# A change to a kernel

A Trainium2 kernel in raw Bass. Each change is traced through the code before it is run; then its result is given, and at the end why.

## The inputs

From the reference program:

~~~python
D_MODEL = 1024
BATCH = 1
SEQ = 256
DEPTH = 2
N_A_LAYERS = DEPTH // 2
N_B_LAYERS = DEPTH - N_A_LAYERS
N_DENSE_LAYERS = (DEPTH + 1) // 2
N_MOE_LAYERS = DEPTH // 2
A_HEADS = 8
A_HEAD_DIM = D_MODEL // A_HEADS
A_WIDTH = A_HEADS * A_HEAD_DIM
A_CHUNK = 32
B_HEADS = 16
B_KV_HEADS = 4
B_GROUP = B_HEADS // B_KV_HEADS
B_HEAD_DIM = D_MODEL // B_HEADS
CMP_BLOCK = 32
CMP_STRIDE = 16
CMP_HIDDEN = 256
SEL_BLOCK = 32
N_SELECT = 8
WINDOW = 512
Q_BLOCK = 64
N_BRANCH = 3
D_FF = 2816
N_EXPERTS = 8
TOP_K = 2
D_FF_EXPERT = 3584
NORM_EPS = 1e-6
SEL_BIG = 1e9
TINY = 1e-30
kernel_name = "yoco_hgrn2_nsa_moe_trunk"
_drawn_inputs = setup_inputs
def setup_inputs(seed: int = 0) -> dict:
    key = jax.random.key(seed)
    ks = jax.random.split(key, 25)
    dh = B_HEAD_DIM
    kv_cols = 6 * B_KV_HEADS * dh
    nsa_cols = B_HEADS * dh + N_BRANCH * B_HEADS
    return {
        "x": _normal(ks[0], (BATCH, SEQ, D_MODEL), 1.0),
        "norm_mix": 1.0 + _normal(ks[1], (DEPTH, D_MODEL), 0.02),
        "norm_ffn": 1.0 + _normal(ks[2], (DEPTH, D_MODEL), 0.02),
        "hgrn_w_in": _normal(ks[3], (N_A_LAYERS, D_MODEL, 4 * A_WIDTH), D_MODEL ** -0.5),
        "hgrn_w_out": _normal(ks[4], (N_A_LAYERS, A_WIDTH, D_MODEL), A_WIDTH ** -0.5),
        "hgrn_g_norm": 1.0 + _normal(ks[5], (N_A_LAYERS, A_HEAD_DIM), 0.02),
        "hgrn_lb_logits": _normal(ks[6], (N_A_LAYERS, A_WIDTH), 0.5),
        "kv_norm": 1.0 + _normal(ks[7], (D_MODEL,), 0.02),
        "kv_w": _normal(ks[8], (D_MODEL, kv_cols), D_MODEL ** -0.5),
        "cmp_pos_k": _normal(ks[9], (CMP_BLOCK, dh), 0.1),
        "cmp_w1_k": _normal(ks[10], (CMP_BLOCK * dh, CMP_HIDDEN), (CMP_BLOCK * dh) ** -0.5),
        "cmp_w2_k": _normal(ks[11], (CMP_HIDDEN, dh), CMP_HIDDEN ** -0.5),
        "cmp_pos_v": _normal(ks[12], (CMP_BLOCK, dh), 0.1),
        "cmp_w1_v": _normal(ks[13], (CMP_BLOCK * dh, CMP_HIDDEN), (CMP_BLOCK * dh) ** -0.5),
        "cmp_w2_v": _normal(ks[14], (CMP_HIDDEN, dh), CMP_HIDDEN ** -0.5),
        "k_norm": 1.0 + _normal(ks[15], (N_BRANCH, dh), 0.02),
        "nsa_w_in": _normal(ks[16], (N_B_LAYERS, D_MODEL, nsa_cols), D_MODEL ** -0.5),
        "nsa_w_out": _normal(ks[17], (N_B_LAYERS, B_HEADS * dh, D_MODEL), (B_HEADS * dh) ** -0.5),
        "nsa_q_norm": 1.0 + _normal(ks[18], (N_B_LAYERS, dh), 0.02),
        "ffn_w_gu": _normal(ks[19], (N_DENSE_LAYERS, D_MODEL, 2 * D_FF), D_MODEL ** -0.5),
        "ffn_w_down": _normal(ks[20], (N_DENSE_LAYERS, D_FF, D_MODEL), D_FF ** -0.5),
        "moe_router": _normal(ks[21], (N_MOE_LAYERS, D_MODEL, N_EXPERTS), D_MODEL ** -0.5),
        "moe_w_gu": _normal(ks[22], (N_MOE_LAYERS, N_EXPERTS, D_MODEL, 2 * D_FF_EXPERT), D_MODEL ** -0.5),
        "moe_w_down": _normal(ks[23], (N_MOE_LAYERS, N_EXPERTS, D_FF_EXPERT, D_MODEL), D_FF_EXPERT ** -0.5),
    }
def setup_inputs(seed=0):
    import zlib
    import numpy as np
    out = dict(_drawn_inputs(seed))
    spreads = {}
    factors = {'hgrn_g_norm': 3.165,
     'kv_norm': 5.166,
     'cmp_pos_k': 5.886,
     'k_norm': 4.073,
     'nsa_q_norm': 8.0,
     'cmp_pos_v': 7.895}
    for name, (base, spread) in spreads.items():
        noise = np.random.default_rng([zlib.crc32(name.encode()), seed]).standard_normal(out[name].shape)
        drawn = base * np.exp(spread * noise) if base else spread * noise
        out[name] = __import__('jax').numpy.asarray(drawn.astype(out[name].dtype))
    for name, factor in factors.items():
        out[name] = (out[name] * factor).astype(out[name].dtype)
    return out
~~~

## The kernel

This version passes the check below. Parts that the changes do not touch are left out, as marked.

~~~python
from contextlib import ExitStack
import concourse.bass as bass
import numpy as np
from concourse import mybir
F32 = mybir.dt.float32
F32R = mybir.dt.float32r
BF16 = mybir.dt.bfloat16
U8 = mybir.dt.uint8
I32 = mybir.dt.int32
ALU = mybir.AluOpType
ACT = mybir.ActivationFunctionType
AX = mybir.AxisListType
P = 128
T, D = 256, 1024
TB, KD = T // P, D // P
NH_A, DH_A = 8, 128
NH, NG, GRP, DH = 16, 4, 4, 64
DA = DH + 2
FF, FFE, NE = 2816, 3584, 8
CB, CS, NCMP, CH = 32, 16, 15, 256
EPS, TINY, NEG = 1e-6, 1e-30, -1e30
SLOTS = 7
ARENA = 16384
ITEM = 4096
N_HGRN_IN, N_HGRN_OUT, N_GU, N_DOWN, N_KV, N_CMP, N_Q, N_OUT = 8, 2, 11, 6, 3, 2, 2, 2
I_HOUT = N_HGRN_IN
I_GU = I_HOUT + N_HGRN_OUT
I_DOWN = I_GU + N_GU
I_KV = I_DOWN + N_DOWN
I_CMP = I_KV + N_KV
I_Q = I_CMP + N_CMP
I_OUT = I_Q + N_Q
I_MOE = I_OUT + N_OUT
HALF, RAWS, PARTS = ITEM // 2, 7, 3
NCH = FFE // 512
PER_E = 3 * NCH
# ... lines 37 to 42 stand in the diff
QT_BANK = ((4, 5), (2, 3), (4, 5), (4, 5))
UNITS = 12
OUT_BANK = (0, 1, 4, 5)
DOWN_BANK = (6, 7, 2, 3)
ROWS = 2 * P
# ... lines 48 to 59 left out
G_MIX0, G_MIX1, G_FFN0, G_FFN1, G_KV, G_HG = 0, 8, 16, 24, 32, 40
# ... lines 61 to 70 left out
    for tb in range(TB):
# ... lines 72 to 101 left out
def trunk(nc, x, norm_mix, norm_ffn, hgrn_w_in, hgrn_w_out, hgrn_g_norm, kv_norm, kv_w,
# ... lines 103 to 105 left out
    with ExitStack() as ctx:
# ... lines 107 to 111 left out
        ring = sb("ring", [P, SLOTS, ITEM])
# ... lines 113 to 116 left out
        xT = sb("xT", [P, KD, T])
# ... lines 118 to 121 left out
        gain = sb("gain", [P, 48])
        gnar = sb("gnar", [P, 4])
        small = sb("small", [P, 512])
        at_arena = -(-nc.sbuf_base // 32) * 32
        arena = sb("arena", [P, ARENA])
        bank = ctx.enter_context(nc.psum_tensor("bank", [P, 8, 512], F32))
# ... lines 128 to 140 left out
        def over(name, shape, at):
            return nc.alloc_sbuf_tensor_at(name, shape, F32R, offset=at)
        raw = ring[:, 1:5, :].rearrange("p s n -> p (s n)")[:, 0:RAWS * HALF].rearrange("p (s n) -> p s n", s=RAWS)
        w_hi = [over(f"w_hi{n}", [P, HALF], at0 + 4 * (ITEM + (RAWS + n) * HALF)) for n in range(PARTS)]
        w_lo = [over(f"w_lo{n}", [P, HALF], at0 + 4 * (ITEM * 6 + n * HALF if n < 2 else 0)) for n in range(PARTS)]
        x_hi, x_lo = (over(f"x_{n}", [P, KD, P], at_xT + 4 * i * KD * P) for i, n in enumerate(("hi", "lo")))
        t_hi, t_lo = (over(f"t_{n}", [P, 2, 4, P], at_arena + 4 * (ARENA - 2048 + 1024 * i)) for i, n in enumerate(("hi", "lo")))
        ring_lo = [over(f"ring_lo{n}", [P, ITEM], at0 + 4 * n * ITEM) for n in range(SLOTS)]
        f_xhi, f_xlo = over("f_xhi", [P, KD, T], at_xs), over("f_xlo", [P, KD, T], at_xT)
# ... lines 150 to 155 stand in the diff
        a_x, a_ql, a_kl = A(NH_A, T), A(NH_A, T), A(NH_A, T)
        a_st = A(2, TB, 4, P)
        a_v = A(TB, D)
        a_so = xT[:, 0:4, :].rearrange("p k t -> p (k t)").rearrange("p (g j t) -> p g j t", g=2, j=4)
        a_sg = xs
        a_oT = arena[:, 4 * 2048:5 * 2048].rearrange("p (k t) -> p k t", k=KD)
        a_on = arena[:, 3 * 2048:4 * 2048].rearrange("p (b n) -> p b n", b=TB)
        a_sq = arena[:, 5 * 2048:6 * 2048].rearrange("p (b n) -> p b n", b=4)
        A = Area(2 * N_GU * T)
        f_sl = A(4, 256)
        f_hm = A(2, TB, 256)
        A = Area()
        b_xk = A(KD, T)
# ... lines 169 to 176 left out
        U = A.at
# ... lines 178 to 181 left out
        b_w2 = A(2, 2, DH)
        b_pos = A(P)
# ... lines 184 to 187 left out
        b_wg = A(KD, 48)
        b_p = b_xk.rearrange("p k t -> p (k t)").rearrange("p (u n) -> p u n", u=2)
        A = Area(U + 2 * 8 * DA + 512)
# ... lines 191 to 193 left out
        A = Area()
# ... lines 195 to 211 left out
        b_zero = arena[:, U + 4096:U + 4096 + 512]
        x_rows = nc.dram_tensor("x_rows", [NE * ROWS, D], F32, kind="Internal").ap()
        y_rows = nc.dram_tensor("y_rows", [NE * ROWS, D], F32, kind="Internal").ap()
        slot_full = [sem(f"slot_full{s}") for s in range(SLOTS)]
        q_used, q_hi, q_lo, f_x_ok, f_h_ok = (sem(n) for n in ("q_used", "q_hi", "q_lo", "f_x_ok", "f_h_ok"))
        x_in, const_in, gain_in, misc_in, wr_in = (sem(n) for n in ("x_in", "const_in", "gain_in", "misc_in", "wr_in"))
# ... lines 218 to 220 left out
        xT_ps, xT_dve, xT_act = sem("xT_ps"), sem("xT_dve"), sem("xT_act")
# ... lines 222 to 227 left out
        sg_ready, res_ps = sem("sg_ready"), sem("res_ps")
# ... lines 229 to 231 left out
        kv_ps, kv_sq, kv_ss, kv_rs, kv_norm_ok, kv_raw = (
            sem(n) for n in ("kv_ps", "kv_sq", "kv_ss", "kv_rs", "kv_norm_ok", "kv_raw"))
# ... lines 234 to 238 left out
        q_ps, q_sq, q_ss, q_rs, qa_ready, qT_ps, qT_ready = (
            sem(n) for n in ("q_ps", "q_sq", "q_ss", "q_rs", "qa_ready", "qT_ps", "qT_ready"))
# ... lines 241 to 249 left out
        zero_made, x_zero, idx_ready, P_ready, x_put, x_full, x_ps, x_hi_ok, x_lo_ok = (
            sem(n) for n in ("zero_made", "x_zero", "idx_ready", "P_ready", "x_put", "x_full", "x_ps", "x_hi_ok", "x_lo_ok"))
# ... lines 252 to 259 left out
        S_SS, S_MS, S_RS = 0, 8, 16
# ... lines 261 to 267 left out
        S_NEG = 450
# ... lines 269 to 278 left out
        def inverse(i, tb):
            at = S_SS + 3 * (2 * i + tb) + 2
# ... lines 281 to 283 left out
        def halves(v, m):
            return v.rearrange("p n t -> p (n t)").rearrange("p (b w m) -> p b w m", w=2, m=m)
        def full(i):
            return 32 * (i // SLOTS + 1)
        def quarter_used(d):
            n, a = divmod(d, 4)
            if n < N_GU:
                return (gu_ps, 2 * n + 2) if a == 3 else (q_used, 3 * n + a + 1)
            return q_used, 3 * N_GU + d - 4 * N_GU + 1
# ... lines 293 to 298 stand in the diff
            if i < I_GU:
                return res_ps, (i - I_HOUT) + 3
            if i < I_DOWN:
                return gu_ps, 2 * (i - I_GU) + 2
            if i < I_KV - 1:
                return quarter_used(4 * (i - I_GU) + 3)
# ... lines 305 to 311 stand in the diff
                return q_ps, i - I_Q + 3
            return res_ps, 8 + (i - I_OUT) + 3
        def gu_item(c, half):
            return half if c == 0 else 3 * c - 1 + half
# ... lines 316 to 330 left out
        def _(sp):
            sp.dma_start(h[:, 0, :], x[0, 0:P, :]).then_inc(x_in, 16)
            sp.dma_start(h[:, 1, :], x[0, P:T, :]).then_inc(x_in, 16)
            i = 0
            def load(parts):
                nonlocal i
                if i >= SLOTS:
                    sp.wait_ge(*left(i - SLOTS))
                for dst, src in parts:
                    sp.dma_start(dst, src).then_inc(slot_full[i % SLOTS], 16)
# ... lines 341 to 360 left out
            for c in range(N_KV):
                load(columns(kv_w, c * 512))
            for a in range(N_CMP):
                dst = slot(i).rearrange("p (j c) -> p j c", j=16)
                load([(dst[DH * kv:DH * kv + DH, :, :],
                       w1[a * 16 * DH:(a + 1) * 16 * DH, :].rearrange("(j d) c -> d j c", d=DH))
# ... lines 367 to 372 stand in the diff
            def halves_of(e, E, first, last):
                for s in range(first, last):
                    (_, kind, c), a = expert_items[s // 2], s % 2
                    if not (isinstance(E, int) and HALVES * E + s < RAWS):
                        sp.wait_ge(lo_ready, E * HALVES + (s - RAWS + 1))
                    if kind == "down":
# ... lines 379 to 383 left out
                    dst = raw[:, s % RAWS, :].rearrange("p (k c) -> p k c", c=D if kind == "down" else 512)
                    sp.dma_start(dst, src).then_inc(raw_full[s % RAWS], 16)
            def all_experts(E0):
                halves_of(0, E0, 0, RAWS)
                with sp.Fori(0, NE - 1) as e:
# ... lines 389 to 401 stand in the diff
            with sp.If(most > P):
                all_experts(NE)
                sp.wait_ge(h_ready, 13)
            for j in range(4):
                half, tb = divmod(j, 2)
                sp.wait_ge(sc_taken, j + 1)
                sp.dma_start(out[0, P * tb:P * tb + P, 512 * half:512 * half + 512],
                             h[:, tb, 512 * half:512 * half + 512]).then_inc(out_done, 16)
            sp.wait_ge(out_done, 64)
        @block.gpsimd
        def _(pool):
# ... lines 413 to 438 left out
                inverse_rms(S_O + 12 * j, 4, DH_A, oss_ready, j + 1, ors_ready)
            norm(1)
            norm(2)
            for tb in range(TB):
# ... lines 443 to 448 stand in the diff
                           b_zero.unsqueeze(1).broadcast_to([P, 2, 512])).then_inc(y_out, 16)
            for j in range(4):
                inverse_rms(S_K + 12 * j, 4, DH, kv_ss, j + 1, kv_rs)
            for n in range(4):
                inverse_rms(S_Q + 24 * n, 8, DH, q_ss, n + 1, q_rs)
                if n == 0:
                    inverse_rms(S_C, 1, DH, kc_ss, 1, kc_rs)
# ... lines 456 to 458 left out
            def stored(e, E, q):
                pool.wait_ge(y_ready, E + (2 + q))
                pool.dma_start(rows(y_rows, e, q), m_y).then_inc(y_out, 16)
# ... lines 462 to 467 left out
            def all_experts(E0, q):
                if q:
                    pool.wait_ge(x_ps, 2 * E0)
                    pool.dma_start(m_xg, rows(x_rows, 0, q)).then_inc(x_full, 16)
                with pool.Fori(0, NE - 1) as e:
                    E = e + E0
                    pool.wait_ge(x_ps, E * 2 + 2)
                    pool.dma_start(m_xg, rows(x_rows, e + 1, q)).then_inc(x_full, 16)
# ... lines 476 to 479 left out
            pool.wait_ge(x_zero, 64)
# ... lines 481 to 498 left out
        def _(act):
# ... lines 500 to 542 left out
            for n in range(9):
# ... lines 544 to 557 left out
                if n < 8:
                    act.wait_ge(proj_ready, 9 + n)
                    it, tb = divmod(n % 4, 2)
# ... lines 561 to 568 left out
            def o_turned(j):
                tb, grp = divmod(j, 2)
                act.wait_ge(oT_ps, j + 1)
                act.activation(a_oT[:, 4 * grp:4 * grp + 4, P * tb:P * tb + P],
                               bank[:, 4 + j, :].rearrange("p (k t) -> p k t", k=4),
                               ACT.Copy, scale=gain[:, G_HG:G_HG + 1]).then_inc(oT_act, 1)
# ... lines 575 to 583 left out
            def round_to(n):
                for d in range(quarters[0], min(n, N_QUART)):
                    act.wait_ge(slot_full[(I_GU + d // 4) % SLOTS], full(I_GU + d // 4))
                    if d >= F_PARTS:
                        act.wait_ge(*quarter_used(d - F_PARTS))
                    act.activation(f_whi[d % F_PARTS][:, :], quarter(d)[0], ACT.Copy).then_inc(q_hi, 1)
# ... lines 590 to 592 left out
            for j in range(4):
                tb, k0 = j // 2, 4 * (j % 2)
                act.wait_ge(xT_ps, 5 + j)
# ... lines 596 to 598 left out
                last.then_inc(f_x_ok, 1)
                if j % 2:
                    squared(1, tb, 2 * tb + 2, junk)
            for n in range(N_GU + 1):
                round_to(min(4 * n + 6, 4 * N_GU + F_PARTS))
                if n < N_GU:
                    for j in (2 * n, 2 * n + 1):
# ... lines 606 to 609 left out
                        act.activation(f_sl[:, j % 4, :], bank[:, j % 4, 0:256], ACT.Silu,
                                       scale=inverse(1, j % 2)).then_inc(sl_ready, 1)
                if n:
                    act.wait_ge(hT_ps, n)
                    act.activation(f_hhi[:, 2 * n - 2:2 * n, :].rearrange("p b t -> p (b t)"), bank[:, 4 + (n - 1) % 2, :],
                                   ACT.Copy).then_inc(f_h_ok, 1)
            round_to(N_QUART)
            def shared_turned(j, g0, dst):
                tb, k0 = j // 2, 4 * (j % 2)
                act.wait_ge(xT_ps, 9 + j)
                for k in range(k0, k0 + 4):
# ... lines 621 to 639 stand in the diff
                    act.activation(b_raw[:, tb, 0:512].rearrange("p (g v d) -> p v g d", v=2, g=NG),
                                   bank[:, KV_BANK[j], :].rearrange("p (v g d) -> p v g d", v=2, g=NG),
                                   ACT.Copy, scale=inverse(2, tb)).then_inc(kv_raw, 1)
                else:
                    if j > 2:
                        act.wait_ge(kv_ss, j - 2)
                    step(act.activation(b_v[:, it - 1, tb, :], bank[:, KV_BANK[j], 256:512], ACT.Copy,
# ... lines 647 to 652 stand in the diff
            act.wait_ge(gate_ps, 2)
            for tb in range(TB):
                act.wait_ge(neg_ok, tb + 1)
                act.activation(b_gate[:, tb, :], bank[:, 6, 64 * tb:64 * tb + 48], ACT.Exp,
                               scale=small[:, S_NEG + tb:S_NEG + tb + 1]).then_inc(gate_exp, 1)
            def q_square(n):
                act.wait_ge(q_ps, n + 1)
# ... lines 660 to 663 left out
                act.activation(b_sq[:, :], bank[:, Q_BANK[n], :], ACT.Square, scale=inverse(2, n // 2)).then_inc(q_sq, 1)
# ... lines 665 to 678 left out
            def turned_copied(u):
# ... lines 680 to 682 left out
                act.activation(b_pT[:, u % 2, 4:8, :], bank[:, 5, :].rearrange("p (n t) -> p n t", n=4),
                               ACT.Copy).then_inc(pT_act, 1)
            def heads_copied(tb, g):
                act.wait_ge(heads_ps, NG * tb + g + 1)
                act.activation(xT[:, 2 * g:2 * g + 2, P * tb:P * tb + P],
                               heads_bank(g).rearrange("p (k t) -> p k t", k=2), ACT.Copy).then_inc(heads_ok, 1)
# ... lines 689 to 733 left out
            def gathered(half, G, b=7):
                act.wait_ge(x_ps, G * 2 + (half + 1))
                for k in range(4 * half, 4 * half + 4):
                    last = act.activation(x_hi[:, k, :], bank[:, b, P * (k % 4):P * (k % 4) + P], ACT.Copy,
                                          scale=gain[:, G_FFN1 + k:G_FFN1 + k + 1])
# ... lines 739 to 795 left out
        def _(dve):
# ... lines 797 to 841 left out
            for n in range(1, 9):
                m = LEVELS[n]
                for grp in range(2):
                    hs = slice(4 * grp, 4 * grp + 4)
                    c_, x_, q_, k_, ql, kl = (halves(v[:, hs, :], m) for v in (a_c, a_x, a_q, a_k, a_ql, a_kl))
# ... lines 847 to 850 left out
                for grp in range(2):
                    take_pairs(n - 1, grp)
                    hs = slice(4 * grp, 4 * grp + 4)
                    c_, x_, q_, k_, ql, kl = (halves(v[:, hs, :], m) for v in (a_c, a_x, a_q, a_k, a_ql, a_kl))
# ... lines 855 to 864 left out
            for j in range(4):
# ... lines 866 to 875 left out
                dve.tensor_tensor(d3, d3, small[:, st + 8:st + 12].unsqueeze(2).broadcast_to([P, 4, DH_A]),
                                  ALU.mult).then_inc(on_ready, 1)
            quarters = [0]
            def rest_to(n):
                for d in range(quarters[0], min(n, N_QUART)):
                    dve.wait_ge(q_hi, d + 1)
                    dve.tensor_tensor(quarter(d)[1], quarter(d)[0], f_whi[d % F_PARTS][:, :].bitcast(F32),
                                      ALU.subtract).then_inc(q_lo, 1)
                quarters[0] = n
            rest_to(F_PARTS)
            def residual(first, j):
                tb, half = divmod(j, 2)
                dve.wait_ge(res_ps, first + j + 1)
# ... lines 889 to 891 left out
            def inner_low(j):
                tb, k0 = j // 2, 4 * (j % 2)
                dve.wait_ge(f_x_ok, j + 1)
# ... lines 895 to 899 left out
                last.then_inc(xT_dve, 1)
# ... lines 901 to 908 left out
            for n in range(N_GU + 1):
                rest_to(min(4 * n + 6, 4 * N_GU + F_PARTS))
                if n < N_GU:
                    for tb in range(TB):
# ... lines 913 to 916 left out
                        dve.scalar_tensor_tensor(f_hm[:, n % 2, tb, :], bank[:, j % 4, 256:512], inverse(1, tb),
                                                 f_sl[:, j % 4, :], ALU.mult, ALU.mult).then_inc(hm_ready, 1)
                if n:
                    dve.wait_ge(f_h_ok, n)
                    dve.tensor_tensor(f_hlo[:, 2 * n - 2:2 * n, :].rearrange("p b t -> p (b t)"), bank[:, 4 + (n - 1) % 2, :],
                                      f_hhi[:, 2 * n - 2:2 * n, :].rearrange("p b t -> p (b t)").bitcast(F32),
                                      ALU.subtract).then_inc(hT_ready, 1)
            rest_to(N_QUART)
            def shared_turned(j, g0, dst):
                tb, k0 = j // 2, 4 * (j % 2)
                dve.wait_ge(xT_ps, 9 + j)
                for k in range(k0, k0 + 4):
# ... lines 929 to 942 stand in the diff
                                  AX.X, ALU.add).then_inc(ss, 1)
                dve.wait_ge(rs, j + 1)
                dve.scalar_tensor_tensor(dst[:, :, 0:DH], src.rearrange("p (n d) -> p n d", n=n), inverse(2, j % 2),
                                         small[:, st + 2 * n:st + 3 * n].unsqueeze(2).broadcast_to([P, n, DH]),
                                         ALU.mult, ALU.mult)
                dve.tensor_copy(dst[:, :, DH:DA], pos).then_inc(told, 1)
# ... lines 949 to 955 left out
            def key_turned(j):
                br, tb = divmod(j, 2)
                dve.wait_ge(kT_ps, j + 1)
                dve.tensor_scalar(b_kT[0:DA, br, :, P * tb:P * tb + P],
                                  bank[0:DA, KT_BANK[j], :].rearrange("p (g t) -> p g t", g=NG),
                                  gnar[0:DA, GK + 1 + br:GK + 2 + br], None, ALU.mult).then_inc(kT_ready, 1)
# ... lines 962 to 965 left out
            def query_normed(n):
                it, tb = n % 2, n // 2
# ... lines 968 to 974 left out
                dve.scalar_tensor_tensor(dst[:, :, 0:DH], bank[:, Q_BANK[n], :].rearrange("p (n d) -> p n d", n=8),
                                         inverse(2, tb), small[:, st + 16:st + 24].unsqueeze(2).broadcast_to([P, 8, DH]),
                                         ALU.mult, ALU.mult)
                dve.tensor_copy(dst[:, :, DH:DA], pos.rearrange("p (n w) -> p n w", w=2)).then_inc(qa_ready, 1)
            def query_turned(n):
                it, tb = n % 2, n // 2
                for a in range(2):
                    dve.wait_ge(qT_ps, 2 * n + a + 1)
                    hh = 8 * it + 4 * a
# ... lines 984 to 992 stand in the diff
                                bank[:, 2 + tb, :].rearrange("p (g t) -> p g t", g=NG)).then_inc(cT_ready, 1)
            dve.wait_ge(pos_ps, 1)
            dve.tensor_copy(b_posT, bank[:, 1, 0:CB]).then_inc(pos_ready, 1)
# ... lines 996 to 1001 stand in the diff
                    src = b_cT[:, g, CS * par:CS * par + 32 * k].rearrange("p (i j) -> p j i", j=32)
# ... lines 1003 to 1014 stand in the diff
                last = dve.tensor_copy(
                    b_hid[:, kv, :, :].rearrange("p n (g c) -> p n g c", g=NG)[:, :, :, 0:NCMP],
                    bank[:, 3, 256 * kv:256 * kv + 256].rearrange("p (n x) -> p n x", n=2)[:, :, 0:NG * NCMP]
# ... lines 1018 to 1028 left out
            dve.tensor_copy(b_kca[:, DH:DA], cf[:, C_CPOS:C_CPOS + 2]).then_inc(kca_ready, 1)
# ... lines 1030 to 1035 left out
            dve.tensor_scalar(b_kc[0:DA, :], bank[0:DA, 3, 0:P], gnar[0:DA, GK:GK + 1], None,
                              ALU.mult).then_inc(kcT_ready, 1)
# ... lines 1038 to 1043 left out
            def compressed_masked(tb):
# ... lines 1045 to 1047 left out
                dve.tensor_tensor(b_cp, bank[:, 5, :].rearrange("p (n c) -> p n c", n=NH),
                                  cf[:, C_CMASK + 32 * tb:C_CMASK + 32 * tb + 32].unsqueeze(1)
                                  .broadcast_to([P, NH, 32]), ALU.add).then_inc(cs_taken, 1)
                dve.wait_ge(cs_taken, tb + 1)
            def compressed_shifted(tb):
# ... lines 1053 to 1055 left out
                dve.tensor_tensor(b_cp, b_cp, small[:, st:st + 16].unsqueeze(2).broadcast_to([P, NH, 32]),
                                  ALU.subtract).then_inc(cs_shift, 1)
            def compressed_probs(tb):
# ... lines 1059 to 1066 left out
                dve.tensor_tensor(b_cp, b_cp, small[:, st + 16:st + 32].unsqueeze(2).broadcast_to([P, NH, 32]),
                                  ALU.mult).then_inc(cp_ready, 1)
# ... lines 1069 to 1101 left out
            def added(j):
                tb, half = divmod(j, 2)
# ... lines 1104 to 1301 left out
        def _(pe):
            mm, tp = nc.tensor.matmul, nc.tensor.transpose
# ... lines 1304 to 1316 left out
            def arrived(i):
                pe.wait_ge(slot_full[i % SLOTS], full(i))
            def cols(i):
                return slot(i).rearrange("p (k c) -> p k c", k=KD)
# ... lines 1321 to 1360 left out
            for n in range(9):
                if n < 8:
                    it, tb = divmod(n, 2)
# ... lines 1364 to 1423 left out
            def gu_quarter(n, a):
                wh, wl = parts(4 * n + a, 512)
                for kind, (x_, w) in enumerate(((f_xhi, wh), (f_xlo, wh), (f_xhi, wl))):
                    if kind == 2:
                        pe.wait_ge(q_lo, 4 * n + a + 1)
# ... lines 1429 to 1436 left out
            def down_quarter(f):
                wh, wl = parts(4 * N_GU + f, D)
# ... lines 1439 to 1441 left out
                for kind, tb, c in order:
                    if (kind, tb, c) == (2, 0, 0):
                        pe.wait_ge(q_lo, 4 * N_GU + f + 1)
                    x_, w = ((f_hhi, wh), (f_hlo, wh), (f_hhi, wl))[kind]
                    last = mm(bank[:, DOWN_BANK[2 * tb + c], :], x_[:, f, P * tb:P * tb + P], w[:, 0, 512 * c:512 * c + 512],
                              start=f == 0 and kind == 0, stop=f == 2 * N_GU - 1 and kind == 2)
                    if f == 2 * N_GU - 1 and kind == 2:
                        last.then_inc(res_ps, 1)
# ... lines 1450 to 1460 left out
            for n in range(N_GU):
                if n >= 2:
                    pe.wait_ge(hm_ready, 2 * n - 2)
                for a in range(4):
# ... lines 1465 to 1467 left out
                    if n == 0 and a == 2:
                        pe.wait_ge(xT_dve, 6)
# ... lines 1470 to 1474 left out
                    inner_turn(N_GU)
                if f % 2 == 0:
                    pe.wait_ge(hT_ready, f // 2 + 1)
                down_quarter(f)
# ... lines 1479 to 1491 stand in the diff
                for g in range(NG):
# ... lines 1493 to 1504 stand in the diff
                for g in range(NG):
                    last = tp(bank[:, 2 + tb, P * g:P * g + P], b_raw[:, tb, P * g:P * g + P], ident)
                last.then_inc(cT_ps, 1)
            tp(bank[:, 1, 0:CB], b_pos[0:CB, :], ident[0:CB, 0:CB]).then_inc(pos_ps, 1)
# ... lines 1509 to 1533 left out
            for kv in range(2):
                pe.wait_ge(hs_ready, kv + 1)
                for half in range(2):
                    n = 2 * kv + half
# ... lines 1538 to 1550 stand in the diff
                for a in range(2):
                    for hh in range(4):
                        last = tp(bank[0:DA, QT_BANK[n][a], P * hh:P * hh + P], b_aug[:, n % 2, 4 * a + hh, :], ident)
                    last.then_inc(qT_ps, 1)
# ... lines 1555 to 1622 left out
            def out_half(j, ks=range(KD)):
                tb, c = divmod(j, 2)
                arrived(I_OUT + c)
                for k in ks:
                    last = mm(bank[:, OUT_BANK[j], :], xT[:, k, P * tb:P * tb + P], cols(I_OUT + c)[:, k, :],
                              start=k == 0, stop=k == KD - 1)
                    if k == KD - 1:
                        last.then_inc(res_ps, 1)
# ... lines 1631 to 1633 left out
            for kv in range(2):
                for half in range(2):
                    last = mm(bank[:, 2, DH * kv:DH * kv + DH], b_hid[:, kv, half, :], b_w2[:, kv, half, :],
                              start=half == 0, stop=half == 1)
                last.then_inc(kvc_ps, 1)
            pe.wait_ge(kT_ready, 4)
            query(1)
            pe.wait_ge(kca_ready, 1)
# ... lines 1642 to 1662 stand in the diff
                if u + 2 < UNITS:
                    pe.wait_ge(p_ready, u + 1)
                    if u + 2 == 2 * NG:
                        pe.wait_ge(qT_ready, 8)
# ... lines 1667 to 1740 left out
            def product(dst, s, E, hi, lo, width, start, stop, told=None):
                pe.wait_ge(hi_ready, E * HALVES + (s + 1))
                wh, wl = part_of(s, w_hi), part_of(s, w_lo)
# ... lines 1744 to 1746 left out
                for k, n, b in order:
                    if (k, n, b) == (0, 2, 0):
                        pe.wait_ge(lo_ready, E * HALVES + (s + 1))
                    x_, w = ((hi, wh), (lo, wh), (hi, wl))[n]
# ... lines 1751 to 1757 left out
            def wide(c, up, E):
                for a in range(2):
                    if c == 0 and up == 0:
                        pe.wait_ge(x_lo_ok, E * 2 + (a + 1))
                    ks = range(4 * a, 4 * a + 4)
# ... lines 1763 to 1846 left out
        args.append(nc.dram_tensor(name, a.shape, mybir.dt.from_np(a.dtype), kind="ExternalInput").ap())
# ... lines 1848 to 1851 left out
~~~

## The check

Each version is built for the chip and then run in the instruction-level simulator with its race detector on. The run must end, and the outputs must be finite and agree with the reference within bounds. A version can fail by a data race, a semaphore race, a deadlock, NaN or inf, wrong values, a read of memory that it has not written, or a refusal by the build. The simulator fills memory that was never written with NaN and refuses most reads of bytes that still belong to an earlier tile.

## Change 1, to the kernel above

~~~diff
--- before.py
+++ after.py
@@ -37,6 +37,8 @@
 HALVES = 2 * PER_E
 QUART, F_PARTS = ITEM // 4, 3
 N_QUART = 4 * N_GU + FF // P
+N_PLACE = ((6, 0), (6, 2), (0, 0), (0, 2), (1, 0), (1, 2), (6, 0))
+N_PLACE_FREE = (2, 2, 4, 4, 6, 6, 4)
 KV_BANK = (4, 5, 6, 7, 0, 1)
 KT_BANK = (6, 7, 0, 1)
 Q_BANK = (0, 1, 6, 7)
@@ -150,6 +152,10 @@
         f_hlo, f_hhi = over("f_hlo", [P, 2 * N_GU, T], at_arena), over("f_hhi", [P, 2 * N_GU, T], at_arena + 4 * (2 * N_GU * T + 2048))
         f_whi = [over(f"f_whi{n}", [P, QUART], at_arena + 4 * (ARENA - (n + 1) * QUART)) for n in range(F_PARTS)]
         assert 4 * N_GU * T + 2048 + F_PARTS * QUART <= ARENA
+        n_arena = [over(f"n_arena{n}", [P, QUART], at_arena + 4 * at) for n, at in enumerate((2048, 9600, 10624))]
+        n_xhi, n_xlo = over("n_xhi", [P, KD, T], at_arena), over("n_xlo", [P, KD, T], at_arena + 4 * 6144)
+        q_xhi = ring_lo[6][:, 2 * QUART:4 * QUART].rearrange("p (k t) -> p k t", k=KD)
+        q_xlo = ring_lo[0][:, 0:2 * QUART].rearrange("p (k t) -> p k t", k=KD)
         ident = cf[:, C_ID:C_ID + P]
         A = Area()
         a_q, a_k, a_c = A(NH_A, T), A(NH_A, T), A(NH_A, T)
@@ -293,6 +299,23 @@
         def quarter(d):
             s, a = (I_GU + d // 4) % SLOTS, slice(QUART * (d % 4), QUART * (d % 4) + QUART)
             return ring[:, s, a], ring_lo[s][:, a]
+        def n_item(s):
+            return I_KV + s // 4 if s < 4 * N_KV else I_Q + s // 4 - N_KV
+        def n_quarter(s):
+            i, a = n_item(s) % SLOTS, slice(QUART * (s % 4), QUART * (s % 4) + QUART)
+            return ring[:, i, a], ring_lo[i][:, a]
+        def n_high(s):
+            if s < 6:
+                return (f_whi + n_arena)[s][:, :]
+            i, a = N_PLACE[s // 2 - 3]
+            a += s % 2
+            return ring_lo[i][:, QUART * a:QUART * a + QUART]
+        def n_free(s):
+            if s < 2:
+                return quarter_used(N_QUART - F_PARTS + s)
+            if s < 6:
+                return res_ps, 8
+            return kv_ps, N_PLACE_FREE[s // 2 - 3]
         def left(i):
             if i < I_HOUT:
                 return proj_ready, 2 * i + 2
@@ -305,7 +328,7 @@
             if i < I_KV:
                 return res_ps, 8
             if i < I_CMP:
-                return kv_ps, 2 * (i - I_KV) + 2
+                return q_ps, 4
             if i < I_Q:
                 return hid_ps, 2
             if i < I_OUT:
@@ -367,6 +390,12 @@
                       for kv, w1 in enumerate((cmp_w1_k, cmp_w1_v))])
             for c in range(N_Q):
                 load(columns(nsa_w_in[0], c * 512))
+            sp.wait_ge(zero_made, 1)
+            for a in range(2):
+                sp.dma_start(x_rows.rearrange("(n p) c -> p n c", p=P)[:, :, 512 * a:512 * a + 512],
+                             b_zero.unsqueeze(1).broadcast_to([P, 2 * NE, 512])).then_inc(x_zero, 16)
+                sp.dma_start(y_rows.rearrange("(n q p) c -> q p n c", q=2, p=P)[1, :, :, 512 * a:512 * a + 512],
+                             b_zero.unsqueeze(1).broadcast_to([P, NE, 512])).then_inc(x_zero, 16)
             for c in range(N_OUT):
                 load(columns(nsa_w_out[0], c * 512))
             assert i == I_MOE
@@ -389,13 +418,7 @@
                     halves_of(e, e + E0, RAWS, HALVES)
                     halves_of(e + 1, e + (E0 + 1), 0, RAWS)
                 halves_of(NE - 1, E0 + NE - 1, RAWS, HALVES)
-            sp.wait_ge(zero_made, 1)
-            for a in range(2):
-                sp.dma_start(x_rows.rearrange("(n p) c -> p n c", p=P)[:, :, 512 * a:512 * a + 512],
-                             b_zero.unsqueeze(1).broadcast_to([P, 2 * NE, 512])).then_inc(x_zero, 16)
-                sp.dma_start(y_rows.rearrange("(n q p) c -> q p n c", q=2, p=P)[1, :, :, 512 * a:512 * a + 512],
-                             b_zero.unsqueeze(1).broadcast_to([P, NE, 512])).then_inc(x_zero, 16)
-            sp.wait_ge(*left(I_Q))
+            sp.wait_ge(q_ps, 4)
             all_experts(0)
             sp.wait_ge(route_ready, 3)
             most = sp.value_load(flag[0:1, 0:1], min_val=0, max_val=T)
@@ -443,6 +466,7 @@
                 pool.wait_ge(rs_ready, 5 + tb)
                 pool.tensor_scalar(small[:, S_NEG + tb:S_NEG + tb + 1], inverse(2, tb), -1.0, None,
                                    ALU.mult).then_inc(neg_ok, 1)
+            pool.wait_ge(kv_ps, 2)
             pool.memset(b_zero, 0.0).then_inc(zero_made, 1)
             pool.wait_ge(zero_made, 1)
             pool.dma_start(y_rows[(NE - 1) * ROWS:(NE - 1) * ROWS + P, :].rearrange("p (a c) -> p a c", a=2),
@@ -621,19 +645,53 @@
                     last = act.activation(dst[:, k, P * tb:P * tb + P], bank[:, j, P * (k - k0):P * (k - k0) + P],
                                           ACT.Copy, scale=gain[:, g0 + k:g0 + k + 1])
                 last.then_inc(xT_act, 1)
-            shared_turned(1, G_KV, b_xk)
-            shared_turned(3, G_KV, b_xk)
+            def weight_high(*ss):
+                for s in ss:
+                    i = n_item(s)
+                    act.wait_ge(slot_full[i % SLOTS], full(i))
+                    act.wait_ge(*n_free(s))
+                    act.activation(n_high(s), n_quarter(s)[0], ACT.Copy).then_inc(q_hi, 1)
+            def rows_high(j):
+                tb, k0 = j // 2, 4 * (j % 2)
+                act.wait_ge(res_ps, 8)
+                act.wait_ge(xT_ps, 9 + j)
+                for k in range(k0, k0 + 4):
+                    last = act.activation(n_xhi[:, k, P * tb:P * tb + P], bank[:, j, P * (k - k0):P * (k - k0) + P],
+                                          ACT.Copy, scale=gain[:, G_KV + k:G_KV + k + 1])
+                last.then_inc(f_x_ok, 1)
+            def query_rows_high(half):
+                act.wait_ge(kv_ps, 6)
+                act.wait_ge(xT_dve, 12)
+                act.wait_ge(xT_act, 4)
+                act.activation(q_xhi[:, 4 * half:4 * half + 4, :], xT[:, 4 * half:4 * half + 4, :],
+                               ACT.Copy).then_inc(f_x_ok, 1)
+            weight_high(0, 1)
+            rows_high(0)
+            rows_high(1)
+            weight_high(2)
+            rows_high(2)
+            weight_high(3)
+            rows_high(3)
             squared(2, 0, 6)
             squared(2, 1, 8)
+            weight_high(4, 5)
             shared_turned(1, G_MIX1, xT)
             shared_turned(3, G_MIX1, xT)
-            act.dma_start(b_pos[0:CB, 0:DH], cmp_pos_k).then_inc(misc_in, 16)
-            act.dma_start(b_pos[0:CB, DH:2 * DH], cmp_pos_v).then_inc(misc_in, 16)
-            for kv, w2 in enumerate((cmp_w2_k, cmp_w2_v)):
-                act.dma_start(b_w2[:, kv, :, :], w2.rearrange("(b p) d -> p b d", p=P)).then_inc(misc_in, 16)
-            act.dma_start(b_wg, nsa_w_in[0, :, D:D + 48].rearrange("(k p) c -> p k c", p=P)).then_inc(misc_in, 16)
             for j in range(6):
                 it, tb = divmod(j, 2)
+                if j == 1:
+                    weight_high(6, 7)
+                if j == 2:
+                    act.dma_start(b_pos[0:CB, 0:DH], cmp_pos_k).then_inc(misc_in, 16)
+                    act.dma_start(b_pos[0:CB, DH:2 * DH], cmp_pos_v).then_inc(misc_in, 16)
+                    for kv, w2 in enumerate((cmp_w2_k, cmp_w2_v)):
+                        act.dma_start(b_w2[:, kv, :, :], w2.rearrange("(b p) d -> p b d", p=P)).then_inc(misc_in, 16)
+                    act.dma_start(b_wg, nsa_w_in[0, :, D:D + 48].rearrange("(k p) c -> p k c", p=P)).then_inc(misc_in, 16)
+                    weight_high(8, 9)
+                if j == 3:
+                    weight_high(10, 11)
+                if j == 4:
+                    weight_high(12, 13)
                 act.wait_ge(kv_ps, j + 1)
                 act.wait_ge(rs_ready, 5 + tb)
                 if it == 0:
@@ -647,6 +705,10 @@
                                         scale=inverse(2, tb)))
                     act.activation(b_sq[:, 0:256], bank[:, KV_BANK[j], 0:256], ACT.Square,
                                    scale=inverse(2, tb)).then_inc(kv_sq, 1)
+            query_rows_high(0)
+            weight_high(14, 15)
+            query_rows_high(1)
+            weight_high(16, 17, 18, 19)
             for kv in range(2):
                 act.wait_ge(hid_ps, kv + 1)
                 act.activation(b_hs[0:NG * NCMP, kv, :], bank[0:NG * NCMP, 4 + kv, 0:CH], ACT.Silu).then_inc(hs_ready, 1)
@@ -929,14 +991,41 @@
                     last = dve.tensor_scalar(dst[:, k, P * tb:P * tb + P], bank[:, j, P * (k - k0):P * (k - k0) + P],
                                              gain[:, g0 + k:g0 + k + 1], None, ALU.mult)
                 last.then_inc(xT_dve, 1)
+            def weight_low(*ss):
+                for s in ss:
+                    dve.wait_ge(q_hi, N_QUART + s + 1)
+                    dve.tensor_tensor(n_quarter(s)[1], n_quarter(s)[0], n_high(s).bitcast(F32),
+                                      ALU.subtract).then_inc(q_lo, 1)
+            def rows_low(j):
+                tb, k0 = j // 2, 4 * (j % 2)
+                dve.wait_ge(f_x_ok, 4 + j + 1)
+                for k in range(k0, k0 + 4):
+                    last = dve.scalar_tensor_tensor(n_xlo[:, k, P * tb:P * tb + P],
+                                                    bank[:, j, P * (k - k0):P * (k - k0) + P],
+                                                    gain[:, G_KV + k:G_KV + k + 1],
+                                                    n_xhi[:, k, P * tb:P * tb + P].bitcast(F32), ALU.mult, ALU.subtract)
+                last.then_inc(xT_dve, 1)
+            def query_rows_low(half):
+                ks = slice(4 * half, 4 * half + 4)
+                dve.wait_ge(f_x_ok, 8 + half + 1)
+                dve.tensor_tensor(q_xlo[:, ks, :], xT[:, ks, :], q_xhi[:, ks, :].bitcast(F32),
+                                  ALU.subtract).then_inc(xT_dve, 1)
+            weight_low(0)
             residual(4, 0)
             residual(4, 1)
-            shared_turned(0, G_KV, b_xk)
             residual(4, 2)
             residual(4, 3)
-            shared_turned(2, G_KV, b_xk)
+            weight_low(1)
+            rows_low(0)
+            rows_low(1)
+            weight_low(2)
+            rows_low(2)
+            weight_low(3)
+            rows_low(3)
             shared_turned(0, G_MIX1, xT)
+            weight_low(4, 5)
             shared_turned(2, G_MIX1, xT)
+            weight_low(6, 7)
             def normed(j, n, width, job_sem, ss, rs, st, src, dst, told, pos):
                 dve.wait_ge(job_sem, j + 1)
                 dve.tensor_reduce(small[:, st:st + n], b_sq[:, 0:n * width].rearrange("p (n d) -> p n d", n=n),
@@ -984,9 +1073,12 @@
                     dve.tensor_scalar(b_qT[0:DA, hh:hh + 4, P * tb:P * tb + P],
                                       bank[0:DA, QT_BANK[n][a], :].rearrange("p (n t) -> p n t", n=4),
                                       gnar[0:DA, GQ:GQ + 1], None, ALU.mult).then_inc(qT_ready, 1)
+            dve.wait_ge(kv_ps, 2)
             dve.memset(b_hid, 0.0).then_inc(init_ok, 1)
             dve.memset(b_vc, 0.0).then_inc(init_ok, 1)
+            weight_low(8, 9)
             key_normed(0)
+            weight_low(10, 11)
             for tb in range(TB):
                 dve.wait_ge(cT_ps, tb + 1)
                 dve.tensor_copy(b_cT[:, :, P * tb:P * tb + P],
@@ -996,6 +1088,7 @@
             key_normed(1)
             dve.wait_ge(cT_ready, 2)
             dve.wait_ge(pos_ready, 1)
+            dve.wait_ge(kv_ps, 4)
             for g in range(NG):
                 for par in range(2):
                     k = (NCMP + 1 - par) // 2
@@ -1003,12 +1096,19 @@
                     dst = b_cin[:, :, g, par:NCMP:2]
                     last = dve.tensor_tensor(dst, src, b_posT.unsqueeze(2).broadcast_to([P, CB, k]), ALU.add)
             last.then_inc(cin_ready, 1)
+            weight_low(12, 13)
+            dve.wait_ge(kv_ps, 6)
             key_turned(0)
             key_normed(2)
             key_turned(1)
+            query_rows_low(0)
+            weight_low(14, 15)
             key_normed(3)
+            query_rows_low(1)
+            weight_low(16, 17)
             key_turned(2)
             key_turned(3)
+            weight_low(18, 19)
             dve.wait_ge(init_ok, 2)
             dve.wait_ge(hsT_ps, 2)
             for kv in range(2):
@@ -1479,13 +1579,27 @@
             for j in range(4):
                 pe.wait_ge(h_ready, 5 + j)
                 turn_block(h, j // 2, 4 * (j % 2), j, xT_ps)
+            def halves_of_item(s):
+                high, low = [], []
+                for d in (s, s + 1):
+                    for v, to in ((n_high(d), high), (n_quarter(d)[1], low)):
+                        to += [v[:, 512 * k:512 * k + 512] for k in range(2)]
+                return high, low
             def shared(j):
                 it, tb = divmod(j, 2)
-                if tb == 0:
-                    arrived(I_KV + it)
-                for k in range(KD):
-                    last = mm(bank[:, KV_BANK[j], :], b_xk[:, k, P * tb:P * tb + P], cols(I_KV + it)[:, k, :],
-                              start=k == 0, stop=k == KD - 1)
+                for a in range(2):
+                    s = 4 * it + 2 * a
+                    pe.wait_ge(q_hi, N_QUART + s + 2)
+                    pe.wait_ge(f_x_ok, 4 + 2 * tb + a + 1)
+                    wh, wl = halves_of_item(s)
+                    for kind, (x_, w) in enumerate(((n_xhi, wh), (n_xhi, wl), (n_xlo, wh))):
+                        if kind == 1:
+                            pe.wait_ge(q_lo, N_QUART + s + 2)
+                        if kind == 2:
+                            pe.wait_ge(xT_dve, 6 + 2 * tb + a + 1)
+                        for k in range(4 * a, 4 * a + 4):
+                            last = mm(bank[:, KV_BANK[j], :], x_[:, k, P * tb:P * tb + P], w[k % 4],
+                                      start=k == 0 and kind == 0, stop=k == KD - 1 and kind == 2)
                 last.then_inc(kv_ps, 1)
             def key_turn(j):
                 pe.wait_ge(kv_norm_ok, j + 1)
@@ -1493,12 +1607,9 @@
                     last = tp(bank[0:DA, KT_BANK[j], P * g:P * g + P], b_aug[:, j % 2, g, :], ident)
                 last.then_inc(kT_ps, 1)
             for j in range(4):
-                if j < 2:
-                    pe.wait_ge(xT_dve, 7 + j)
-                    pe.wait_ge(xT_act, 3 + j)
                 shared(j)
-            pe.wait_ge(xT_dve, 10)
-            pe.wait_ge(xT_act, 6)
+            pe.wait_ge(xT_dve, 12)
+            pe.wait_ge(xT_act, 4)
             pe.wait_ge(misc_in, 80)
             pe.wait_ge(kv_raw, 2)
             for tb in range(TB):
@@ -1538,13 +1649,22 @@
                     last = tp(bank[:, 3, P * n:P * n + NG * NCMP], b_hs[0:NG * NCMP, kv, P * half:P * half + P],
                               ident[0:NG * NCMP, 0:NG * NCMP])
                 last.then_inc(hsT_ps, 1)
-            def query(n, ks=range(KD)):
+            def query(n, halves=(0, 1)):
                 it, tb = n % 2, n // 2
-                arrived(I_Q + it)
-                for k in ks:
-                    last = mm(bank[:, Q_BANK[n], :], xT[:, k, P * tb:P * tb + P], cols(I_Q + it)[:, k, :],
-                              start=k == 0, stop=k == KD - 1)
-                    if k == KD - 1:
+                for a in halves:
+                    s = 4 * N_KV + 4 * it + 2 * a
+                    pe.wait_ge(q_hi, N_QUART + s + 2)
+                    pe.wait_ge(f_x_ok, 8 + a + 1)
+                    wh, wl = halves_of_item(s)
+                    for kind, (x_, w) in enumerate(((q_xhi, wh), (q_xlo, wh), (q_xhi, wl))):
+                        if kind == 1:
+                            pe.wait_ge(xT_dve, 12 + a + 1)
+                        if kind == 2:
+                            pe.wait_ge(q_lo, N_QUART + s + 2)
+                        for k in range(4 * a, 4 * a + 4):
+                            last = mm(bank[:, Q_BANK[n], :], x_[:, k, P * tb:P * tb + P], w[k % 4],
+                                      start=k == 0 and kind == 0, stop=k == KD - 1 and kind == 2)
+                    if a:
                         last.then_inc(q_ps, 1)
             def query_turn(n):
                 pe.wait_ge(qa_ready, n + 1)
@@ -1642,21 +1762,21 @@
             tp(bank[0:DA, 3, 0:P], b_kca, ident).then_inc(kcT_ps, 1)
             pe.wait_ge(gate_exp, 2)
             query_turn(0)
-            query(2, range(0, 4))
+            query(2, (0,))
             pe.wait_ge(kcT_ready, 1)
             query_turn(1)
-            query(2, range(4, 8))
+            query(2, (1,))
             pe.wait_ge(qT_ready, 4)
             compressed_scores(0)
             scores(0, range(4))
             compressed_scores_turn(0)
             scores(1, range(4))
-            query(3, range(0, 4))
+            query(3, (0,))
             pe.wait_ge(p_ready, 1)
             scores(2, range(4))
             pe.wait_ge(cs_taken, 1)
             turn(0)
-            query(3, range(4, 8))
+            query(3, (1,))
             copied(0)
             compressed_turn(0)
             for u in range(1, UNITS):
~~~

### Trace

1. Hunks in order.
- Constants `N_PLACE`, `N_PLACE_FREE`: ring slot and quarter for high parts s = 6..19, and the `kv_ps` value that frees each.
- New F32R aliases `n_arena` (arena 2048, 9600, 10624), `n_xhi` (arena 0..2048), `n_xlo` (6144..8192), `q_xhi` (slot 6, quarters 2-3), `q_xlo` (slot 0, quarters 0-1).
- Helpers `n_item`, `n_quarter`, `n_high`, `n_free`.
- `left`: KV items are freed by `q_ps, 4`.
- SP: zeroing DMAs move before the `N_OUT` loads; `left(I_Q)` becomes `q_ps, 4`.
- Pool: `kv_ps` 2 before `memset(b_zero)`.
- ACT: `weight_high`, `rows_high`, `query_rows_high`; two `shared_turned(.., b_xk)` removed; `misc_in` DMAs move into trip j = 2.
- DVE: `weight_low`, `rows_low`, `query_rows_low`; waits on `kv_ps` 2, 4, 6.
- PE: `shared` and `query` become three-term products into `KV_BANK` and `Q_BANK`; waits change to `xT_dve` 12 and `xT_act` 4.

2. Indices. I_GU = 10, I_DOWN = 21, I_KV = 27, I_CMP = 30, I_Q = 32, I_OUT = 34. Slots: items 27, 28, 29 use 6, 0, 1; items 30, 31 use 2, 3; items 32, 33 use 4, 5; items 34, 35 use 6, 0. N_QUART = 44 + 22 = 66.

3. Counts. `f_x_ok` is 4 after the FFN, 5..8 after `rows_high`, 9..10 after `query_rows_high`. `xT_dve` was 6 (old waits began at 7); `rows_low` gives 7..10, the two `G_MIX1` turns 11, 12, `query_rows_low` 13, 14. `xT_act` was 2 (old waits began at 3), now 4 after two turns. `q_hi` and `q_lo` are incremented in order s = 0..19, so `N_QUART + s + 2` means parts s and s+1. All new waits match.

4. High-part places. s = 0, 1 go to `f_whi[0]`, `f_whi[1]`, last used by quarters 63, 64; `quarter_used(63 + s)` names them. s = 2..5 wait for `res_ps` 8. Does any place get overwritten while still read?
- s = 6, 7: slot 6 quarters 0-1 hold lows 0, 1 of item 27, read by `shared(0)`, `shared(1)`; free at `kv_ps` 2.
- s = 8, 9: slot 6 quarters 2-3, also 2.
- s = 10..13: slot 0, item 28, read through `shared(3)`; 4.
- s = 14..17: slot 1, item 29; 6.
- s = 18, 19: slot 6 quarters 0-1 hold highs 6, 7, read by `shared(2)`, `shared(3)`; 4.
- `q_xhi` replaces highs 8, 9 and `q_xlo` replaces highs 10, 11, read through `shared(5)`; `query_rows_high` waits for `kv_ps` 6, and `query_rows_low` follows through `f_x_ok`.
DVE's reads of each high precede the `q_lo` value PE waited for. Loads 34, 35 into slots 6, 0 wait for `q_ps` 4. Every reuse is ordered.

5. Cycle check on KV. ACT j = 1 needs `kv_ps` 2 for parts 6, 7; `shared(0..1)` need parts 0..3 only. `shared(2)` needs 4..7, `shared(4)` needs 8..11. Parts 10, 11 (j = 3) need `kv_ps` 4. PE waits for `misc_in` 80 after `shared(3)`; ACT issues those DMAs at j = 2. DVE `weight_low(10, 11)` follows `key_normed(0)`, which needs `kv_sq` 1 from ACT j = 2. The `cT_ps` transposes come after `shared(3)` and need `kv_raw` 2 only. No cycle appears. At j = 4 `weight_high(12, 13)` needs item 32, loaded after `left(25)` = `quarter_used(63)`, long past.

6. Cycle check on queries. ACT runs `query_rows_high` and parts 14..19 before the `hid_ps` wait. `weight_high(16..)` needs item 33, after `left(26)` = `res_ps` 8. DVE `weight_low(18, 19)` precedes the `hsT_ps` wait. `query(1)` needs `q_lo` up to part 19, which DVE gives after `key_turned(3)`; PE already waits for `kT_ready` 4 there. Could `query(0)` stand before `key_turn(3)` on PE? It needs `xT_dve` 14 and parts 12..15; `query_rows_low(1)` follows `key_normed(3)`, which needs only `kv_sq` 4, so that order would also run. SP waits for `zero_made`, which needs `kv_ps` 2, with all KV loads already issued. The waits are satisfiable.

7. PSUM banks 0..3 hold the turned rows. `rows_high(j)` on ACT precedes `rows_low(j)` through `f_x_ok`. The Trainium skill, "PSUM — Partial Sum Buffer", states that two engines on one bank and quadrant at once collide, reads against reads included. Is there an unordered ACT/DVE pair?
- DVE `shared_turned(0, G_MIX1)` and `(2, ...)` read banks 0, 2 after `rows_low(0)`, `rows_low(2)`, which follow ACT's reads of them. Ordered.
- ACT `shared_turned(1, G_MIX1, xT)` reads bank 1 and `shared_turned(3, ...)` reads bank 3. Its one wait is `act.wait_ge(xT_ps, 9 + j)`. DVE now reads banks 1 and 3 in `rows_low(1)`, `rows_low(3)`; previously DVE read the turned rows only in banks 0 and 2.

8. What stands between on ACT? `weight_high(2)`, `(3)`, `(4, 5)` wait for `slot_full` and `res_ps` 8; `rows_high` waits for `res_ps`, `xT_ps`. None depends on `rows_low`. `squared(2, 0, 6)` and `squared(2, 1, 8)` have their body left out; the arguments 6 and 8 match PE's `h_ready` 5 + j count, which `residual(4, 3)` reaches before any `rows_low` on DVE. No printed ACT wait names `xT_dve` until `query_rows_high`. So `rows_low(3)` (four DVE reads of bank 3 after `f_x_ok` 8, `weight_low(3)`) has no order against ACT's `shared_turned(3)`, nor `rows_low(1)` against `shared_turned(1)`. This is an unordered cross-engine bank access in every schedule.

9. Same-region check: the `G_MIX1` writes into `xT` alias `f_xlo`, last read by the gate/up matmuls; DVE and ACT both passed `res_ps` 8 or later. `n_xhi` and `n_xlo` overlay `f_hlo` (0..5632), `f_sl`/`f_hm` (5632..7680) and `f_hhi` (from 7680); `rows_high` waits for `res_ps` 8 and `rows_low` follows it.

10. Arena overlays. `n_arena` and `n_xlo` lie over b-area buffers whose offsets are left out (`b_cin`, `b_kT` among them). The added waits on `kv_ps` 2, 4, 6 precede some of those writes; whether they cover all cannot be formed from the printed lines.

11. Legality. `rows_low` takes one PSUM tensor, one SBUF tensor and a pointer scalar. `weight_low` and `query_rows_low` take two SBUF inputs from partition 0. Matmul operands are both F32R with N = 512, one bank. Each group starts once at k = 0, kind 0, and stops at k = 7, kind 2. The dropped lo×lo term is negligible. In-place low writes are elementwise at identical addresses.

12. Weighing. Counts, slot reuse and wait cycles close. The finding that remains is step 8: ACT's reads of banks 1 and 3 in `shared_turned(.., G_MIX1, xT)` against DVE's new `rows_low(1)` and `rows_low(3)`, with no semaphore between them. It arises before any KV result is used, so it ranks ahead of possible arena overlaps from step 10. The residual doubt is the unseen body of `squared`. The forecast is a PSUM bank conflict reported as a data race.

Verdict before the run: it fails with a data race (chance of passing: 36 in 100).

### Result

The version failed with a data race.

~~~text
PsumBankConflict: PSUM bank conflict (core 0): Activation READ(bank) and the earlier DVE READ(bank) both use PSUM bank 1, partitions 0-31, and nothing orders them: the earlier instruction is DVE instruction #255 and engine Activation is only synchronized with DVE instructions through #246.
Prior Instruction I-3587 : DVE TensorScalarPtr out=[dt.float32r@n_xlo_77_set+1792:[[2048, 128], [1, 128]]] in=[dt.float32@bank_set+896:[[4096, 128], [1, 128]], dt.float32@gain_set+39:[[48, 128], [1, 1]], dt.float32@n_xhi_76_set+1792:[[2048, 128], [1, 128]]] op0=AluOpType.mult reverse0=False op1=AluOpType.subtract reverse1=False apply_transpose=False is_tensor_scalar_addr=False is_scalar_tensor_tensor=True is_tensor_tensor_scan=False negate_second_output=False  update:S[xT_dve]++1
Current Instruction I-1828 : ACT Activation wait:S[xT_ps]>=10 out=[dt.float32@xT_set+1024:[[2048, 128], [1, 128]]] in=[dt.float32@bank_set+512:[[4096, 128], [1, 128]], 0, dt.float32@gain_set+12:[[48, 128], [1, 1]], 0] func=ActivationFunctionType.Copy 
~~~

## Trying a fix

Steps 7 and 8 already found this fault. The later instruction, waiting for `xT_ps` 10, is the first read in ACT's `shared_turned(1, G_MIX1, xT)`; the earlier DVE #255 is the last of `rows_low(1)`, raising `xT_dve` to 8. ACT needs 8 there and, for bank 3, 10.

~~~diff
--- before.py
+++ after.py
@@ -676,5 +676,7 @@
             squared(2, 1, 8)
             weight_high(4, 5)
+            act.wait_ge(xT_dve, 8)
             shared_turned(1, G_MIX1, xT)
+            act.wait_ge(xT_dve, 10)
             shared_turned(3, G_MIX1, xT)
             for j in range(6):
~~~

The count is 6 before `rows_low`, which raises it to 7..10, so 8 and 10 name the last DVE reads of banks 1 and 3. Those reads need only `weight_high` and `rows_high` results that ACT issues earlier, so no cycle forms. The later increments 11 and 12 come from the same engine, in order. The remaining risk is an arena overlap with buffers placed on left-out lines, hidden until now; a pass is still likelier than not. Chance of passing: 69 in 100.

The patched version passed the check.

The run confirms that both waits are satisfiable and the check is clear, the left-out arena offsets included; the patched version was not run on a chip. The patch cures the fault. The wait for 10 alone orders bank 3, a pair never reported. One phrase is too narrow: "need only `weight_high` and `rows_high` results" leaves out `residual`, whose `dve.wait_ge(res_ps, first + j + 1)` DVE passes first; no cycle follows.

## Why change 1 failed

The Trainium skill, "PSUM — Partial Sum Buffer", gives the rule: two engines on one bank and quadrant at once collide, read against read and disjoint columns included. On a chip an overlap raises `PSUM_COLLISION` and can return wrong data (not run). Before the change DVE's `shared_turned` took the turned rows in banks 0 and 2 and ACT's took those in banks 1 and 3, so each had one reading engine.

The trace in hindsight. The forecast was right. Steps 7 and 8 decided it, and both hold. Two side remarks are too narrow: step 5's "need `kv_raw` 2 only" leaves out PE's printed waits on `xT_dve` 12, `xT_act` 4 and `misc_in` 80 before those transposes, and step 6's "needs only `kv_sq` 4" leaves out the printed `dve.wait_ge(rs, j + 1)` in `normed`; the patched version keeps these waits and ends, so neither closes a cycle. Step 8 left a doubt about the left-out body of `squared`; the message settles it, since it reports that nothing orders the two reads. The second pair, bank 3, was not reported, but the patched version orders it with `xT_dve` 10. Step 10 rested on left-out arena offsets, and step 6 on the unprinted position of `query(0)`; the patched version keeps those lines and the simulator reports neither a race nor a deadlock there.

To carry over. When a change gives a PSUM bank a reader on a second engine, as in a high/low split across ScalarE and VectorE, list every access by another engine to that bank in the same 32-partition quadrants, and find the wait that orders it before or after the new read. A wait on the TensorE producer alone does not order two readers.
